# A change to a kernel

A Trainium2 kernel in raw Bass. Each change is traced through the code before it is run; then its result is given, and at the end why.

## The inputs

From the reference program:

~~~python
D_MODEL = 1024
BATCH = 1
SEQ = 512
DEPTH = 1
CHUNK = 64
D_MIX = D_MODEL
D_POOL = D_MIX // 2
D_LRU = D_MIX - D_POOL
POOL_WINDOWS = (2, 4, 8, 16)
POOL_GROUPS = len(POOL_WINDOWS)
POOL_GW = D_POOL // POOL_GROUPS
LRU_HEADS = 8
LRU_HD = D_LRU // LRU_HEADS
CONV_W = 4
LRU_C = 8.0
PEER_HEADS = 8
PEER_NKEYS = 128
PEER_N = PEER_NKEYS * PEER_NKEYS
PEER_DKEY = 256
PEER_TOPK = 16
PEER_BLOCK = 128
LN_EPS = 1e-5
ALPHA = (2.0 * DEPTH) ** 0.25
BETA = (8.0 * DEPTH) ** -0.25
kernel_name = "hybrid_pool_rglru_peer_deepnorm_adaln"
_drawn_inputs = setup_inputs
def setup_inputs(seed: int = 0) -> dict:
    key = jax.random.key(seed)
    ks = jax.random.split(key, 32)
    f32 = jnp.float32
    D = D_MODEL
    L = DEPTH
    def nrm(k, shape, s):
        return jax.random.normal(k, shape, f32) * s
    gate_slots = jnp.repeat(jnp.array([0.0, 0.0, 1.0, 0.0, 0.0, 1.0], f32), D)
    a_c = jax.random.uniform(ks[15], (L, D_LRU), f32, 0.9, 0.999)
    a0 = a_c ** (1.0 / LRU_C)
    return {
        "x": nrm(ks[0], (BATCH, SEQ, D), 1.0),
        "c": nrm(ks[1], (BATCH, D), 1.0),
        "ln0_g": 1.0 + nrm(ks[2], (D,), 0.02),
        "ln0_b": nrm(ks[3], (D,), 0.02),
        "ada_w": nrm(ks[4], (L, D, 6 * D), 0.2 * D ** -0.5),
        "ada_b": gate_slots + nrm(ks[5], (L, 6 * D), 0.02),
        "w_in": nrm(ks[6], (L, D, D_POOL + 2 * D_LRU), D ** -0.5),
        "pool_w": nrm(ks[7], (L, POOL_GROUPS, POOL_GW, POOL_GW), POOL_GW ** -0.5),
        "pool_scale": 1.0 + nrm(ks[8], (L, D_POOL), 0.02),
        "conv_w": nrm(ks[9], (L, CONV_W, 1, D_LRU), CONV_W ** -0.5),
        "conv_b": nrm(ks[10], (L, D_LRU), 0.02),
        "lru_wa": nrm(ks[11], (L, LRU_HEADS, LRU_HD, LRU_HD), LRU_HD ** -0.5),
        "lru_ba": nrm(ks[12], (L, LRU_HEADS, LRU_HD), 0.02),
        "lru_wx": nrm(ks[13], (L, LRU_HEADS, LRU_HD, LRU_HD), LRU_HD ** -0.5),
        "lru_bx": nrm(ks[14], (L, LRU_HEADS, LRU_HD), 0.02),
        "lru_lambda": jnp.log(a0) - jnp.log1p(-a0),
        "w_out": nrm(ks[16], (L, D_MIX, D), BETA * D_MIX ** -0.5),
        "ln1_g": 1.0 + nrm(ks[17], (L, D), 0.02),
        "ln1_b": nrm(ks[18], (L, D), 0.02),
        "peer_wq": nrm(ks[19], (L, D, PEER_HEADS * PEER_DKEY), D ** -0.5),
        "peer_k1": nrm(ks[20], (L, PEER_NKEYS, PEER_DKEY // 2), (PEER_DKEY // 2) ** -0.5),
        "peer_k2": nrm(ks[21], (L, PEER_NKEYS, PEER_DKEY // 2), (PEER_DKEY // 2) ** -0.5),
        "peer_u": nrm(ks[22], (L, PEER_N, D), D ** -0.5),
        "peer_v": nrm(ks[23], (L, PEER_N, D), BETA),
        "ln2_g": 1.0 + nrm(ks[24], (L, D), 0.02),
        "ln2_b": nrm(ks[25], (L, D), 0.02),
    }
def setup_inputs(seed=0):
    import zlib
    import numpy as np
    out = dict(_drawn_inputs(seed))
    spreads = {}
    factors = {'lru_ba': 19.445, 'lru_bx': 5.725, 'ln2_g': 8.167, 'ln2_b': 8.021, 'pool_scale': 2.791}
    for name, (base, spread) in spreads.items():
        noise = np.random.default_rng([zlib.crc32(name.encode()), seed]).standard_normal(out[name].shape)
        drawn = base * np.exp(spread * noise) if base else spread * noise
        out[name] = __import__('jax').numpy.asarray(drawn.astype(out[name].dtype))
    for name, factor in factors.items():
        out[name] = (out[name] * factor).astype(out[name].dtype)
    return out
~~~

## The kernel

This version passes the check below. Parts that the changes do not touch are left out, as marked.

~~~python
from contextlib import ExitStack
import concourse.bass as bass
from concourse import mybir
from concourse.alu_op_type import AluOpType as ALU
F32 = mybir.dt.float32
F32R = mybir.dt.float32r
F16 = mybir.dt.float16
U32 = mybir.dt.uint32
I32 = mybir.dt.int32
ACT = mybir.ActivationFunctionType
AX = mybir.AxisListType
P = 128
D = 1024
KD = D // P
S = 512
TB = S // P
DENSE = TB - 1
SD = DENSE * P
XB = TB - 1
NMOD = 6
# ... lines 21 to 24 left out
DK = 256
NK = 128
K = 16
# ... lines 28 to 42 stand in the diff
CAND_A = 4 * K
CAND = CAND_A + (K - 4) * 4
# ... lines 45 to 51 left out
GT = 2
# ... lines 53 to 57 left out
CLOSE = 2
# ... lines 59 to 63 left out
DH = D // 2
TOK = 2
PAIRS = 4
STEPS = DENSE * 2 * 4
BATCH = PAIRS * TOK
BUFS = 4
STAGE_T = 64
NST = SD // STAGE_T
# ... lines 72 to 74 left out
COLS = {}
_n = 0
for _name, _w in (("c", 8), ("ada_b", 48), ("ln0_g", 8), ("ln0_b", 8), ("ln1_g", 8), ("ln1_b", 8),
                  ("pool_scale", 4), ("conv_b", 4), ("lru_ba", 4), ("lru_bx", 4), ("lam", 4),
                  ("conv_w", 16)):
    COLS[_name] = (_n, _n + _w)
    _n += _w
# ... lines 82 to 89 stand in the diff
Y_BANKS = 7
AT_NATURAL = 1
X_STORE = 5
STORE_PARTS = tuple(slice(a, a + NT // 8) for a in range(0, NT // 2, NT // 8))
# ... lines 94 to 105 left out
    def link(self, ins):
        ins.then_inc(self.sem, 1)
        self.n += 1
        self.eng.wait_ge(self.sem, self.n if self.reg is None else self.reg * self.per + self.n)
def build(nc, x, cols, rows, consts, ada_w, w_in, w_out, wq, pool_w, wa, wx, k1t, k2t, ut, u, v, out):
    ctx = ExitStack()
    with ctx:
        def sb(name, shape, dt=F32):
            return ctx.enter_context(nc.sbuf_tensor(name, shape, dt))
        def sem(name):
            return ctx.enter_context(nc.semaphore(name))
        gates = nc.dram_tensor("gates_dram", [NT // 2, P, NST, 2 * STAGE_T], F32, kind="Internal").ap()
        x_dram = nc.dram_tensor("x_between_dram", [TB, P, D], F32, kind="Internal").ap()
        early = nc.dram_tensor("early_dram", [T_EARLY, P, SD], F32, kind="Internal").ap()
        bank = [ctx.enter_context(nc.psum_tensor(f"bank{i}", [P, 512], F32)) for i in range(8)]
# ... lines 121 to 124 left out
        col = sb("col", [P, NCOLS])
        mod = sb("mod", [P, 48])
# ... lines 127 to 135 left out
        before = ExitStack()
        ARENA = 23552
        wbuf = before.enter_context(nc.sbuf_tensor("wbuf", [P, SLOTS * KD * CHUNK_C], F32))
        arena = before.enter_context(nc.sbuf_tensor("arena", [P, ARENA], F32))
# ... lines 140 to 143 left out
        u_raw = sb("u_raw", [P, RT, KD, P])
# ... lines 145 to 168 left out
        def vec(name, j=None):
            a, b = COLS[name]
            return col[:, a:b] if j is None else col[:, a + j:a + j + 1]
        silu_c = sc[:, 0:8]
        scale1, bias1, scale2, bias2 = (sc[:, 8 * n:8 * n + 8] for n in (1, 2, 3, 4))
# ... lines 174 to 176 left out
        piece_buf = wbuf[:, :].rearrange("p (s k n) -> p s k n", s=SLOTS, k=KD)
        def carve(spec):
            at, got = 0, []
            for shape in spec:
# ... lines 181 to 183 left out
                a = arena[:, at:at + n]
# ... lines 185 to 189 left out
                at += n
            assert at <= ARENA, at
            return got
        AFTER_H = ARENA - 4 * CHUNK_C
# ... lines 194 to 200 stand in the diff
        third_q = w_lo.rearrange("p r s n -> p (r s n)").rearrange("p (w k n) -> p w k n", w=2, k=KD)
        third = v_hi.rearrange("p r s d -> p (r s d)")[:, 0:2 * D].rearrange("p (w k n) -> p w k n", w=2, k=KD)
        part = arena[:, ARENA - 2 * CHUNK_C:].rearrange("p (b n) -> p b n", b=2)
        (qT, sq, keys, e1, e2, wt, vs, s_all, s_val, s_pos, s_posf, cand, c_val, c_idx, dec, eq_a, eq_b,
         pk) = carve(
            [(2, 2, S), (2, 2, S), (2, NK), (TB, PICKS), (TB, PICKS), (TB, PICKS), (TB, PICKS),
# ... lines 207 to 211 left out
        stage = [wbuf[:, KD * CHUNK_C:3 * KD * CHUNK_C].rearrange("p (a b) -> p a b", a=NT), stage_b]
# ... lines 213 to 219 left out
        wT = tail[:, key_words + BUFS * hot_words:key_words + BUFS * hot_words + S]
        iT, wThl = (arena[:, a:a + S].bitcast(F16).rearrange("p (b n t) -> p b n t", n=2, t=BATCH)
                    for a in (ARENA - 2 * S, ARENA - S))
# ... lines 223 to 234 left out
        s_piece = [sem(f"piece_landed{n}") for n in range(SLOTS)]
# ... lines 236 to 265 left out
        s_hhi, s_hlo, s_uhi, s_ulo, s_vhi, s_vlo, s_whi, s_wlo, s_keyof = (
# ... lines 267 to 272 left out
        s_wthi, s_wtlo = sem("weights_hi_ready"), sem("weights_lo_ready")
# ... lines 274 to 276 left out
        s_half = [sem(f"first_half_of_piece_{j}_landed") for j in range(NSPLIT)]
# ... lines 278 to 287 left out
        src = {"ada": ada_w, "win": w_in, "wout": w_out, "wq": wq}
        at_piece = {p: n for n, p in enumerate(PIECES)}
        win_order = [j for name, j in PIECES if name == "win"]
        def piece(name, j):
            return piece_buf[:, SLOT_OF[at_piece[(name, j)]]]
        def wait_piece(eng, name, j):
            n = at_piece[(name, j)]
            eng.wait_ge(s_piece[SLOT_OF[n]], 16 * SLOT_OF[:n + 1].count(SLOT_OF[n]))
        def used_up(n):
            name, j = PIECES[n]
            if name == "ada":
                return (s_modmm if j < NSPLIT else s_part), j + 1
            if name == "win":
                return s_wtlo, 4 * (win_order.index(j) + 1)
            if name == "wout":
                return s_ymm, 2 * TB
            return s_centre, 2 * (j + 1)
        def split_of(n):
            if n == 2:
                return third[:, 0], third[:, 1]
            if n == NZ + 2:
                return third_q[:, 0], third_q[:, 1]
            return u_hi[:, n % 2], u_lo[:, n % 2]
        def weights(n):
            if n < NZ:
                return piece("win", win_order[n // 4])[:, :, n % 4 * P:(n % 4 + 1) * P]
# ... lines 314 to 319 stand in the diff
        block = ctx.enter_context(nc.Block())
        @block.sync
        def _(sp):
            for tb in range(TB):
                sp.dma_start(xt[:, tb, :], x[tb * P:(tb + 1) * P, :]).then_inc(s_x[tb], 16)
            for n, (name, j) in enumerate(PIECES):
                slot = SLOT_OF[n]
                if (name, j) == ("ada", 8):
                    sp.wait_ge(s_lru, 1)
                elif slot in SLOT_OF[:n]:
                    sp.wait_ge(*used_up(max(m for m in range(n) if SLOT_OF[m] == slot)))
# ... lines 331 to 340 stand in the diff
                tile = i * RT + (c + RT)
                sp.wait_ge(s_ulo, i * RT + (c + 1))
# ... lines 343 to 349 left out
            sp.wait_ge(s_wtlo, NZ + 4)
# ... lines 351 to 363 left out
            sp.dma_start(late_ada[0], ada_w[10]).then_inc(s_late[0], 16)
            def store_gates(i, b, pairs, done):
                sp.dma_start(gates[pairs, :, i * 2 + b:i * 2 + b + 1, :].rearrange("g p a n -> p g a n"),
                             stage[b].rearrange("p (g j a) t -> p g a (j t)", j=2, a=1)[:, pairs]
# ... lines 368 to 420 left out
            sp.dma_start(late_ada[1], ada_w[11]).then_inc(s_late[1], 16)
# ... lines 422 to 453 left out
        def _(pool):
            def load_rows(g, b, to=(row_g[:, :], row_b[:, :])):
                for row, name in zip(to, (g, b)):
                    r = ROWS.index(name)
                    pool.dma_start(row, rows[r:r + 1, :].to_broadcast([P, D])).then_inc(s_rows, 16)
            def load_gate_bias(name):
                r = ROWS.index(name)
                pool.dma_start(row_gate[:, :], rows[r:r + 1, :].to_broadcast([P, D])).then_inc(s_gatein, 16)
            for buf in (zp[:, :, 0:PAD_P], pa[:, :, 0:PAD_P], pb[:, :, 0:PAD_P], zx[:, :, 0:PAD_C], wab, wxb):
                pool.memset(buf, 0.0).then_inc(s_zero, 1)
            def affine(n):
# ... lines 465 to 467 left out
                tb, cols_of = n // 2 % TB, slice(n % 2 * 512, n % 2 * 512 + 512)
# ... lines 469 to 471 left out
                else:
                    pool.wait_ge(s_x0mul, n - 2 * TB + 1)
                    pool.tensor_tensor(x_of, x_of, row_b[:, cols_of], ALU.add).then_inc(s_x0, 1)
            def lo_weights(n):
# ... lines 476 to 481 stand in the diff
                for o in range(2):
                    pool.dma_start(dst[64 * o:64 * o + 64, :, 64 * o:64 * o + 64],
                                   w[o::2].rearrange("c i j -> i c j")).then_inc(s_gatew, 16)
            pool.dma_start(pw, pool_w.rearrange("g i j -> i g j")).then_inc(s_gatew, 16)
            load_rows("ln0_g", "ln0_b")
# ... lines 487 to 489 left out
            def centre(h):
                pool.wait_ge(s_hmean, h + 1)
                w = piece("wq", h // 2)[:, :, (h % 2) * DK:(h % 2 + 1) * DK]
                pool.tensor_tensor(w, w, hmean[:, h, :].unsqueeze(2).to_broadcast([P, KD, DK]), ALU.add
                                   ).then_inc(s_centre, 1)
            pool.wait_ge(s_wtlo, NZ)
            for n in range(NZ, NZ + 3):
                lo_weights(n)
# ... lines 498 to 502 left out
            for h in range(1, H):
# ... lines 504 to 507 left out
                if h > 1:
                    lo_weights(NZ + 2 * h)
# ... lines 510 to 517 left out
            pool.wait_ge(s_wtlo, NZ + 2 * H)
# ... lines 519 to 530 left out
            def fetch(n):
                of, k = (u, v_rows)[n // PICKS], n % PICKS
                if n >= NBUF:
                    pool.wait_ge(s_used, n - NBUF + 1)
                pool.indirect_dma_start(row_buf(n), None, of, bass.IndirectOffsetOnAxis(ap=pick_at[:, k:k + 1], axis=0)
# ... lines 536 to 546 left out
        def _(act):
            act.dma_start(col[:, :], cols).then_inc(s_col, 16)
            act.dma_start(cst[:, :], consts).then_inc(s_cst, 16)
            act.wait_ge(s_col, 16)
            act.activation(silu_c, vec("c"), ACT.Silu).then_inc(s_silu, 1)
            act.wait_ge(s_absl, 1)
            act.activation(t4[2], t4[0], ACT.Exp, scale=-1.0).then_inc(s_expl, 1)
            def root_of_variance(nth, tb):
                act.wait_ge(s_aggr, TB * nth + tb + 1)
# ... lines 556 to 568 stand in the diff
                                       bias=bias[:, k:k + 1], scale=scale[:, k:k + 1]).then_inc(s_hfull_a, 1)
            def hi_weights(n):
                if n < 2:
                    act.wait_ge(s_first, 16)
                elif n < NZ:
                    wait_piece(act, "win", win_order[n // 4])
                    if n >= 3:
                        act.wait_ge(s_zmm, 1 if n == 4 else n - 1)
                else:
                    m = n - NZ
# ... lines 579 to 581 left out
                    if m < 2:
                        act.wait_ge(s_zmm, NZ - 1 + m)
# ... lines 584 to 587 left out
            for tb in range(TB):
                act.wait_ge(s_nmean, tb + 1)
# ... lines 590 to 598 stand in the diff
                act.wait_ge(s_zmm, n + 1)
                dst = (zx[:, n % 4, PAD_C:], zp[:, n % 4, PAD_P:], zg[:, n % 4, :])[n // 4]
                act.activation(dst, bank[n % Z_BANKS][:, :], ACT.Gelu_apprx_tanh if n >= 8 else ACT.Copy
                               ).then_inc(s_zev, 1)
            def last_tap(c):
                act.activation(xc[:, c, :], bank[c][:, :], ACT.Identity, bias=vec("conv_b", c),
                               scale=vec("conv_w", 4 * (CONV_W - 1) + c)).then_inc(s_tap, 1)
# ... lines 606 to 618 left out
            for n in range(8):
                c, dst, bias = n // 2, (gr, gi)[n % 2], ("lru_ba", "lru_bx")[n % 2]
                act.wait_ge(s_gmm, n + 1)
                act.activation(dst[:, c, :], bank[BANKS_R[n]][:, :], ACT.Sigmoid, bias=vec(bias, c)).then_inc(s_sig, 1)
            act.wait_ge(s_decay, 1)
            act.wait_ge(s_sig, 8)
            for c in range(4):
                act.activation(decayed[:, c, :], gr[:, c, :], ACT.Exp, scale=decay[:, c:c + 1]).then_inc(s_a, 1)
# ... lines 627 to 633 left out
            for c in range(4):
                act.wait_ge(s_bsq, c + 1)
                act.activation(gi[:, c, :], gi[:, c, :], ACT.Sqrt).then_inc(s_sqrt, 1)
# ... lines 637 to 672 left out
            def scores(h):
                act.wait_ge(s_smm, h + 1)
                if h == H // 2:
                    act.wait_ge(s_wtlo, NZ + H)
# ... lines 677 to 713 left out
            for n, (dst, scale) in enumerate(((i1T, 1.0), (i2T, 1.0), (wT[:, 0:2 * P], GATE_UP),
# ... lines 715 to 717 left out
                made = bank[n][:, src_at]
                if n < 2:
                    made = made.rearrange("p (b t) -> p b t", t=BATCH)
                act.activation(dst[:, 0:SD // BATCH] if n < 2 else dst, made, ACT.Copy, scale=scale).then_inc(s_scev, 1)
# ... lines 722 to 724 left out
            for step in range(STEPS):
# ... lines 726 to 728 left out
                for q in range(4):
                    act.wait_ge(s_scmm, 4 + step * 4 + q + 1)
                    at = step % 4 * 16 + 4 * q
# ... lines 732 to 795 left out
        def _(pe):
            def modulation(j):
                pe.wait_ge(s_part, j + 1)
# ... lines 799 to 817 stand in the diff
                pe.wait_ge(s_ln if stage_of else s_ln0, TB)
                for k in chunks:
                    if stage_of and k == KD // 2:
                        pe.wait_ge(s_ln, TB + 1)
                    if k >= len(banks):
                        pe.wait_ge(s_hlo, base + k - len(banks) + 1)
                    for tb in range(TB):
                        mm = pe.transpose(bank[banks[k % len(banks)]][:, tb * P:(tb + 1) * P],
                                          xt[:, tb, k * P:(k + 1) * P], ident)
                    mm.then_inc(s_tr, 1)
            def thrice(out, k, n, pairs):
                (a_hi, a_lo), (b_hi, b_lo) = pairs
                pe.matmul(out, a_hi, b_lo, start=(k == 0), stop=False)
                pe.matmul(out, a_lo, b_hi, start=False, stop=False)
                return pe.matmul(out, a_hi, b_hi, start=False, stop=(k == n - 1))
# ... lines 833 to 866 stand in the diff
                    if n >= Z_BANKS:
                        pe.wait_ge(s_zev, n - Z_BANKS + 1)
# ... lines 869 to 880 stand in the diff
                if BANKS_R[n] == 2:
                    pe.wait_ge(s_zev, 3)
                    pe.wait_ge(s_tap, 3)
                if BANKS_R[n] in BANKS_R[:n]:
                    pe.wait_ge(s_sig, max(m for m in range(n) if BANKS_R[m] == BANKS_R[n]) + 1)
# ... lines 886 to 893 stand in the diff
                    pe.wait_ge(s_poolev, g - 1)
                pe.matmul(bank[4 + g % 2][:, :], pw[:, g, :], (pa, pb)[g % 2][:, g, PAD_P:],
                          start=True, stop=True).then_inc(s_poolmm, 1)
            wait_piece(pe, "wout", 0)
            wait_piece(pe, "wout", 1)
            def mixer_output(n, chunks):
                if 0 in chunks:
                    if n < Z_BANKS:
                        pe.wait_ge(s_zev, NZ - Z_BANKS + n + 1)
                    if n >= Y_BANKS:
                        pe.wait_ge(s_yres, n - Y_BANKS + 1)
                for k in chunks:
# ... lines 906 to 910 left out
                    mm = pe.matmul(bank[n % Y_BANKS][:, :], y_of[:, (n // 2) * P:(n // 2 + 1) * P],
                                   piece("wout", n % 2)[:, k, :], start=(k == 0), stop=(k == KD - 1))
                if KD - 1 in chunks:
                    mm.then_inc(s_ymm, 1)
# ... lines 915 to 918 left out
            modulation(6)
# ... lines 920 to 935 left out
            pe.wait_ge(s_wtlo, NZ + 2)
            for k in range(KD):
                if k + len(BANKS_X) < KD:
                    transposes(1, BANKS_X, range(k + len(BANKS_X), k + len(BANKS_X) + 1))
                pe.wait_ge(s_hlo, KD + k + 1)
                for half in range(2):
                    mm = query_chunk(0, half, k)
                    if k == KD - 1:
                        mm.then_inc(s_qmm, 1)
            def queries(h):
                for half in range(2):
                    pe.wait_ge(s_wtlo, NZ + 2 * h + half + 1)
                    pe.wait_ge(s_qev, h * 2 + (half - 1))
                    for k in range(KD):
                        mm = query_chunk(h, half, k)
                    mm.then_inc(s_qmm, 1)
            def scores(par, h, first, var_at):
# ... lines 953 to 955 left out
                for tb in range(TB):
                    for half in range(2):
                        at = (tb % 2) * DK + half * NK
                        pe.matmul(bank[(2, 5)[par] + tb // 2][:, at:at + NK],
                                  qT[:, par, half, tb * P:(tb + 1) * P], keys[:, half, :], start=True, stop=True)
                for tb in range(TB):
                    for half in range(2):
                        mm = pe.matmul(bank[4][:, var_at(tb)], sq[:, par, half, tb * P:(tb + 1) * P], mean_col,
                                       start=(half == 0), stop=(half == 1))
                mm.then_inc(s_smm, 1)
# ... lines 966 to 979 left out
            def expert_inputs(i, c, b, free, chunks=range(KD)):
# ... lines 981 to 985 left out
                for k in chunks:
                    if in_parts and k == KD // 2:
                        pe.wait_ge(s_ulo, i * RT + (c + 1))
                    mm = thrice(bank[b][:, 0:SD], k, KD, ((u_hi[:, c % GT, k, :], u_lo[:, c % GT, k, :]),
                                                          (h_hi[:, k, 0:SD], h_lo[:, k, 0:SD])))
                if KD - 1 in chunks:
                    mm.then_inc(s_amm, 1)
# ... lines 993 to 1005 left out
            for n, (m, blocks) in enumerate(((e1, range(DENSE)), (e2, range(DENSE)), (wt, range(2)),
# ... lines 1007 to 1009 left out
                for tb in blocks:
                    mm = pe.transpose(bank[n][:, tb * P:(tb + 1) * P], m[:, tb, :], ident)
                mm.then_inc(s_scmm, 1)
            def scatter(step):
                for q in range(4):
# ... lines 1015 to 1017 left out
                    for t in range(4):
                        pair, at = divmod(4 * (q % 2) + t, TOK)
                        pe.matmul(bank[q][:, t * P:(t + 1) * P], onehot[b][:, 1, pair, :, at],
                                  gate[b][:, 0, pair, :, at], start=True, stop=False)
                        mm = pe.matmul(bank[q][:, t * P:(t + 1) * P], onehot[b][:, 1, pair, :, at],
                                       gate[b][:, 1, pair, :, at], start=False, stop=True)
                    mm.then_inc(s_scmm, 1)
# ... lines 1025 to 1031 left out
            for c in range(T_RANK + T_SCATTER, T_EARLY):
                expert_inputs(0, c, BANKS_SCATTER[c % GT], c - (GT - 1))
                if c == T_RANK + T_SCATTER + AT_NATURAL:
                    pe.wait_ge(s_scev, 4 + SD // 4)
                    for k in range(KD):
                        at = bank[2 + k // 4][:, k % 4 * P:(k % 4 + 1) * P]
                        pe.matmul(at, h_hi[:, k, SD:].bitcast(F32), ident, start=True, stop=False)
                        mm = pe.matmul(at, h_lo[:, k, SD:].bitcast(F32), ident, start=False, stop=True)
                        if k % 4 == 3:
                            mm.then_inc(s_hnmm, 1)
# ... lines 1042 to 1053 left out
            def pair(i, c):
# ... lines 1055 to 1057 left out
                for t in range(DENSE):
                    for half in range(2):
                        for j in range(2):
                            w_of, v_of = pair_of(c % 2, j)
                            mm = values(w_of, v_of, t, half, isinstance(i, int) and i + c + j == 0, False)
                mm.then_inc(s_vmm, 1)
            expert_inputs(0, T_EARLY, BANKS_SCATTER[0], T_EARLY - 1)
            pe.wait_ge(s_hnat, 2)
            for n in range(GATE_ROWS * PER):
                if 3 <= n < 11:
                    pe.wait_ge(s_rowg, 2 + n - 2)
# ... lines 1069 to 1078 left out
            for o in range(OUTS):
                for q in range(CLOSE):
                    for j in range(2):
                        w_of, v_of = pair_of(q, j)
                        mm = values(w_of, v_of, o // 2, o % 2, False, q + j == CLOSE)
                mm.then_inc(s_vmm, 1)
            pe.wait_ge(s_wlo, NGROUP)
            pe.wait_ge(s_vlo, NGROUP)
            for o in range(OUTS):
                pe.wait_ge(s_evict, o + 1)
                for q in range(CLOSE):
                    (wh, wl), (vh, vl) = last_w(q), last_v(q)
                    for j in range(2):
                        mm = values((wh[:, j], wl[:, j]), (vh[:, j], vl[:, j]), o // 2, o % 2, q + j == 0, q + j == CLOSE)
                mm.then_inc(s_vmm, 1)
        @block.vector
        def _(ve):
# ... lines 1096 to 1114 left out
            def partial_modulation(j, chunks=range(KD)):
                if 0 in chunks:
                    if j < NSPLIT:
                        ve.wait_ge(s_half[j], 16)
                    elif j < GATE_PIECES[2]:
                        wait_piece(ve, "ada", j)
                    else:
                        ve.wait_ge(s_late[j - GATE_PIECES[2]], 16)
                    if j >= 2:
                        ve.wait_ge(s_modmm, j - 1)
                src_of = piece("ada", j) if j < GATE_PIECES[2] else late_ada[j - GATE_PIECES[2]]
                end = BY_VECTOR[j] if j < NSPLIT else KD
                for k in chunks:
                    if j < NSPLIT and k == KD // 2:
                        wait_piece(ve, "ada", j)
                    if k == 0:
                        link(ve.tensor_scalar(part[:, j % 2, :], src_of[:, k, :], silu_c[:, k:k + 1],
                                              None, ALU.mult))
                        continue
                    last = ve.scalar_tensor_tensor(out=part[:, j % 2, :], in0=src_of[:, k, :],
                                                   scalar=silu_c[:, k:k + 1], in1=part[:, j % 2, :],
                                                   op0=ALU.mult, op1=ALU.add)
                    if k < end - 1:
                        link(last)
                if end - 1 in chunks:
                    last.then_inc(s_part, 1)
            def add_gate_row():
                ve.wait_ge(s_gatein, 16)
                for b in range(2):
                    j = GATE_PIECES[b]
                    ve.wait_ge(s_modmm, j + 1)
                    part_row = row_gate[:, b * 512:(b + 1) * 512]
                    ve.tensor_tensor(part_row, part_row, bank[GATE_BANKS[j]][:, :], ALU.add).then_inc(s_rowg, 1)
            def read_mod(a, b, pieces):
                ve.wait_ge(s_modmm, pieces)
                o = COLS["ada_b"][0]
                link(ve.tensor_tensor(mod[:, a:b], bank[7][:, a:b], col[:, o + a:o + b], ALU.add))
            def scales(shift, scale, g, b, out_scale, out_bias):
                ve.scalar_tensor_tensor(out=out_scale, in0=mod[:, scale:scale + 8], scalar=1.0, in1=vec(g),
                                        op0=ALU.add, op1=ALU.mult)
                link(ve.scalar_tensor_tensor(out=out_bias, in0=mod[:, scale:scale + 8], scalar=1.0, in1=vec(b),
                                             op0=ALU.add, op1=ALU.mult))
# ... lines 1157 to 1174 stand in the diff
                hi, lo = split_of(n)
                ve.wait_ge(s_wthi, n + 1)
                ve.tensor_tensor(lo, weights(n), hi.bitcast(F32), ALU.subtract).then_inc(s_wtlo, 1)
            ve.wait_ge(s_col, 16)
            lam, (al, m, e, r, z, z2, p) = vec("lam"), t4
# ... lines 1180 to 1182 left out
            def decay_terms(nth):
                if nth == 0:
                    ve.wait_ge(s_expl, 1)
                    link(ve.tensor_scalar(z, e, 2.0, None, ALU.add))
# ... lines 1187 to 1191 left out
                for n in range(17, 1, -2):
                    link(ve.scalar_tensor_tensor(out=p, in0=p, scalar=1.0 / n, in1=z2, op0=ALU.add, op1=ALU.mult))
                link(ve.scalar_tensor_tensor(out=p, in0=p, scalar=1.0, in1=z, op0=ALU.add, op1=ALU.mult))
                link(ve.scalar_tensor_tensor(out=p, in0=p, scalar=2.0, in1=m, op0=ALU.mult, op1=ALU.add))
# ... lines 1196 to 1198 left out
                ve.wait_ge(s_x[tb], 16)
                block_stats(tb)
# ... lines 1201 to 1217 stand in the diff
                        shifted = zx[:, c, PAD_C - CONV_W + 1 + t:PAD_C - CONV_W + 1 + t + S]
                        if t == 0:
                            ve.wait_ge(s_zev, c + 1)
                            ve.wait_ge(s_tap, c + 1)
                        last = ve.scalar_tensor_tensor(out=xc[:, c, :], in0=shifted, scalar=vec("conv_w", 4 * t + c),
                                                       in1=xc[:, c, :], op0=ALU.mult, op1=ALU.add)
                        if t == CONV_W - 2:
                            last.then_inc(s_conv, 1)
                    if t < CONV_W - 2:
                        link(last)
# ... lines 1228 to 1242 stand in the diff
                last = ve.tensor_tensor(xc[:, c, :], gi[:, c, :], xc[:, c, :], ALU.mult)
            link(last)
            for c in range(4):
                ve.wait_ge(s_a, c + 1)
                last = ve.tensor_tensor(gi[:, c, :], decayed[:, c, :], decayed[:, c, :], ALU.mult)
            link(last)
            low_weights_of(8)
            for c in range(4):
                ve.wait_ge(s_th, c + 1)
                ve.scalar_tensor_tensor(out=gi[:, c, :], in0=gi[:, c, :], scalar=1.0, in1=gr[:, c, :],
                                        op0=ALU.add, op1=ALU.mult).then_inc(s_bsq, 1)
            ve.wait_ge(s_zev, 8)
            bufs = (zp, pa, pb, pa, pb)
            def window_sums(n):
                a, b, w = bufs[n], bufs[n + 1], WINDOWS[n]
                link(ve.tensor_tensor(b[:, n:, PAD_P:], a[:, n:, PAD_P:], a[:, n:, PAD_P - w // 2:PAD_P - w // 2 + S],
# ... lines 1259 to 1264 stand in the diff
            link(last)
            low_weights_of(10)
            for c in range(4):
# ... lines 1268 to 1273 stand in the diff
            for g, w in enumerate(WINDOWS):
                last = ve.tensor_tensor(ramp[:, g, :], bufs[g + 1][:, g, PAD_P:2 * PAD_P], inv_count[:, g, :], ALU.mult)
# ... lines 1276 to 1282 left out
                ve.tensor_tensor(bufs[g + 1][:, g, PAD_P:2 * PAD_P], ramp[:, g, :], zp[:, g, PAD_P:2 * PAD_P],
                                 ALU.subtract).then_inc(s_pooly, 1)
# ... lines 1285 to 1291 stand in the diff
                    ve.wait_ge(s_rows, 32)
                link(ve.tensor_tensor(xt[:, tb, :], xt[:, tb, :], row_g[:, :], ALU.mult))
# ... lines 1294 to 1299 stand in the diff
                link(ve.tensor_reduce(hsum[:, h, :], w, AX.X, ALU.add))
                ve.tensor_scalar(hmean[:, h, :], hsum[:, h, :], -1.0 / DK, None, ALU.mult).then_inc(s_hmean, 1)
            def last_residual(half):
# ... lines 1303 to 1310 left out
                link(ve.scalar_tensor_tensor(out=piece_x, in0=piece_x, scalar=ALPHA,
                                             in1=y_gated[:, n % 4, :], op0=ALU.mult, op1=ALU.add))
# ... lines 1313 to 1338 left out
            ve.wait_ge(s_rowg, 2)
# ... lines 1340 to 1375 left out
            def route(h):
# ... lines 1377 to 1406 left out
                ve.tensor_reduce(e2[:, :, h * K:(h + 1) * K], eb, AX.X, ALU.add).then_inc(s_e1e2, 1)
# ... lines 1408 to 1469 left out
            def weigh(c):
# ... lines 1471 to 1473 left out
                made = w_raw[:, c % 2 * 2:c % 2 * 2 + 2, :].rearrange("p j (b t) -> p j b t", b=NST)
                ve.tensor_tensor(made, made, gate_in[:, c % 2].rearrange("p b j t -> p j b t"), ALU.mult).then_inc(s_w, 1)
# ... lines 1476 to 1486 left out
            def picks(count):
                for n in range(done[0], done[0] + count):
# ... lines 1489 to 1501 left out
                    ve.scalar_tensor_tensor(out=picked[:, :], in0=rows_of, scalar=pick_g[:, k:k + 1], in1=picked[:, :],
                                            op0=ALU.mult, op1=ALU.add).then_inc(s_used, 1)
                done[0] += count
            def add_late_gate_block(g):
# ... lines 1506 to 1508 left out
                ve.tensor_tensor(part_row, part_row, bank[BANKS_SCATTER[g % 2]][:, SD:], ALU.add).then_inc(s_rowg, 1)
# ... lines 1510 to 1548 left out
            def gate_values(j):
                ve.wait_ge(s_v[j], 16 * (NGROUP // 2))
                ve.wait_ge(s_rowg, 10)
# ... lines 1552 to 1609 left out
            for tb in range(DENSE):
                for half in range(2):
# ... lines 1612 to 1614 left out
                    link(ve.tensor_tensor(piece_x, piece_x, bank[o][:, :], ALU.add))
# ... lines 1616 to 1620 left out
def constants():
    import numpy as np
    a = np.zeros((P, NCONST), np.float32)
    a[:, C_ID:C_ID + P] = np.eye(P)
    a[:, C_IOTA:C_IOTA + P] = np.arange(P)
# ... lines 1626 to 1632 left out
def kernel(x, c, ln0_g, ln0_b, ada_w, ada_b, w_in, pool_w, pool_scale, conv_w, conv_b,
           lru_wa, lru_ba, lru_wx, lru_bx, lru_lambda, w_out, ln1_g, ln1_b,
           peer_wq, peer_k1, peer_k2, peer_u, peer_v, ln2_g, ln2_b):
    import numpy as np
    import concourse.bacc as bacc
    from concourse.bass_utils import run_bass_kernel_spmd
    def chunks(a):
        return np.asarray(a).reshape(-1, P).T
# ... lines 1641 to 1653 stand in the diff
        "ut": np.asarray(peer_u)[0].reshape(NGROUP, GT, P, KD, P).transpose(1, 0, 4, 3, 2).reshape(NT, P, KD, P),
        "v": np.asarray(peer_v)[0].reshape(NT, P, D),
    }
    arrays = {n: np.ascontiguousarray(a) for n, a in arrays.items()}
    nc = bacc.Bacc("TRN2", target_bir_lowering=False, num_devices=1)
    ins = {n: nc.dram_tensor(n + "_dram", a.shape, F32, kind="ExternalInput").ap() for n, a in arrays.items()}
    out = nc.dram_tensor("out_dram", (S, D), F32, kind="ExternalOutput").ap()
    build(nc, *(ins[n] for n in ("x", "cols", "rows", "consts", "ada_w", "w_in", "w_out", "wq", "pool_w",
                                 "wa", "wx", "k1t", "k2t", "ut", "u", "v")), out)
    r = run_bass_kernel_spmd(nc, [{n + "_dram": a for n, a in arrays.items()}], core_ids=[0])
    return r.results[0]["out_dram"].reshape(1, S, D)
~~~

## The check

Each version is built for the chip and then run in the instruction-level simulator with its race detector on. The run must end, and the outputs must be finite and agree with the reference within bounds. A version can fail by a data race, a semaphore race, a deadlock, NaN or inf, wrong values, a read of memory that it has not written, or a refusal by the build. The simulator fills memory that was never written with NaN and refuses most reads of bytes that still belong to an earlier tile.

## Change 1, to the kernel above

~~~diff
--- before.py
+++ after.py
@@ -28,15 +28,18 @@
 PICKS = H * K
 CHUNK_C = 512
 PIECES, SLOT_OF = zip(
-    (("ada", 0), 0), (("ada", 1), 1), (("ada", 2), 2), (("ada", 3), 3),
-    (("win", 1), 0), (("win", 0), 1), (("ada", 4), 2), (("ada", 5), 3), (("win", 2), 2), (("ada", 6), 3),
-    (("wout", 0), 1), (("ada", 7), 3), (("wout", 1), 2), (("ada", 8), 0), (("ada", 9), 3),
-    (("wq", 0), 0), (("wq", 1), 3), (("wq", 2), 1), (("wq", 3), 2))
-BY_VECTOR = (6, 6, 6, 6)
+    (("ada", 0), 0), (("win", 1), 1), (("ada", 1), 2), (("ada", 2), 3), (("ada", 3), 0),
+    (("win", 0), 2), (("win", 2), 3), (("ada", 4), 0), (("ada", 5), 0), (("wout", 0), 2), (("ada", 6), 0),
+    (("wout", 1), 3), (("ada", 8), 1), (("ada", 7), 0), (("ada", 9), 0),
+    (("wq", 0), 1), (("wq", 1), 0), (("wq", 2), 2), (("wq", 3), 3))
+BY_VECTOR = (4, 4, 4, 4)
+PER_PIECE = 2
+MOD_BANKS = (7, 6, 7, 6)
+BY_VECTOR_FULL = (6,)
 NSPLIT = len(BY_VECTOR)
 MOD_UPPER = 64
 SPARE_N = 3 * P
-SPARE_FIRST, SPARE_Z, SPARE_Q = 8, 2, 3
+SPARE_FIRST, SPARE_Q = 8, 3
 GATE_PIECES = (4, 5, 10, 11)
 GATE_BANKS = {4: 6, 5: 5}
 SLOTS = 4
@@ -82,8 +85,8 @@
 NCOLS = _n
 ROWS = ("ln0_g", "ln0_b", "ln1_g", "ln1_b", "ln2_g", "ln2_b", "gate1_b", "gate2_b")
 FIN_PARTS = ((slice(0, D),),) * (DENSE - 1) + ((slice(0, D // 2), slice(D // 2, D)),) + ((slice(0, D),),)
+BANKS_H0 = (2, 3, 4, 5)
 BANKS_X = (2, 3, 4, 5, 6)
-Z_LEAD = 4
 BANKS_R = (4, 5, 6, 2, 4, 5, 6, 4)
 NZ = 12
 Z_BANKS = 4
@@ -194,7 +197,7 @@
         zg, zp, zx, pa, pb, xc, pw = carve(
             [(4, S), (NG, PAD_P + S), (4, PAD_C + S), (NG, PAD_P + S), (NG, PAD_P + S), (4, S), (NG, P)])
         _, wab, wxb = carve([(AFTER_H,), (4, P), (4, P)])
-        gi, decayed = (wbuf[:, n * 4 * S:(n + 1) * 4 * S].rearrange("p (c n) -> p c n", c=4) for n in range(2))
+        gi, decayed = (wbuf[:, (n + 2) * 4 * S:(n + 3) * 4 * S].rearrange("p (c n) -> p c n", c=4) for n in range(2))
         gr = zx[:, :, PAD_C:]
         y_pool, y_lru, y_gated = zp[:, :, PAD_P:], zg, pb[:, :, PAD_P:]
         h_full = pa[:, :, PAD_P:]
@@ -314,6 +317,10 @@
             h, half = divmod(n - NZ, 2)
             at = (h % 2) * DK + half * P
             return piece("wq", h // 2)[:, :, at:at + P]
+        def full_by_vector(stage_of, k):
+            return k % 2 == 0 if stage_of else k in BY_VECTOR_FULL
+        def mod_columns(a):
+            return a.rearrange("p (w k) -> p w k", w=2)
         def of_batch(tables, n):
             return (tables[:, n:n + 1].rearrange("p b n (q t) -> p (b n) q t", q=PAIRS).unsqueeze(3)
                     .to_broadcast([P, 2, PAIRS, P, TOK]))
@@ -331,10 +338,12 @@
                 if name == "ada" and j < NSPLIT:
                     sp.dma_start(piece_buf[:, slot, 0:KD // 2], src[name][j][:, 0:KD // 2]).then_inc(s_half[j], 16)
                     sp.dma_start(piece_buf[:, slot, KD // 2:], src[name][j][:, KD // 2:]).then_inc(s_piece[slot], 16)
+                    if j == NSPLIT - 1:
+                        m, of = SLOT_OF[at_piece[("win", win_order[0])]], src["win"][win_order[0]]
+                        sp.dma_start(piece_buf[:, m, :, 2 * P:], of[:, :, 2 * P:]).then_inc(s_piece[m], 16)
                     continue
                 if (name, j) == ("win", win_order[0]):
                     sp.dma_start(piece_buf[:, slot, :, 0:2 * P], src[name][j][:, :, 0:2 * P]).then_inc(s_first, 16)
-                    sp.dma_start(piece_buf[:, slot, :, 2 * P:], src[name][j][:, :, 2 * P:]).then_inc(s_piece[slot], 16)
                     continue
                 sp.dma_start(piece_buf[:, slot], src[name][j]).then_inc(s_piece[slot], 16)
             def load_u(i, c):
@@ -476,6 +485,8 @@
                 hi, lo = split_of(n)
                 pool.wait_ge(s_wthi, n + 1)
                 pool.tensor_tensor(lo, weights(n), hi.bitcast(F32), ALU.subtract).then_inc(s_wtlo, 1)
+            for n in range(2):
+                lo_weights(n)
             pool.wait_ge(s_piece[0], 32)
             pool.wait_ge(s_zero, 6)
             for dst, w in ((wab, wa), (wxb, wx)):
@@ -556,13 +567,13 @@
                 act.activation(sd[:, tb:tb + 1], mv[:, tb, 1:2], ACT.Sqrt, bias=eps).then_inc(s_sd, 1)
             def modulate(stage_of, banks, scale, bias, chunks=range(KD)):
                 base = KD * stage_of
-                act.wait_ge(s_sc, stage_of + 1)
                 for k in chunks:
+                    act.wait_ge(s_sc, NSPLIT + 1 if stage_of else k // PER_PIECE + 1)
                     act.wait_ge(s_tr, base + k + 1)
                     made = bank[banks[k % len(banks)]][:, :]
                     act.activation(h_hi[:, k, :], made, ACT.Identity,
                                    bias=bias[:, k:k + 1], scale=scale[:, k:k + 1]).then_inc(s_hhi, 1)
-                    if k % 2:
+                    if not full_by_vector(stage_of, k):
                         if base + k >= 4:
                             act.wait_ge(s_hlo, base + k - 3)
                         act.activation(h_full[:, k % 4, :], made, ACT.Identity,
@@ -590,9 +601,8 @@
                 act.activation(xt[:, tb, :], xt[:, tb, :], ACT.Identity, bias=nmean[:, tb:tb + 1],
                                scale=rstd[:, tb:tb + 1]).then_inc(s_ln0, 1)
             hi_weights(0)
-            modulate(0, BANKS_X, scale1, bias1, range(Z_LEAD))
             hi_weights(1)
-            modulate(0, BANKS_X, scale1, bias1, range(Z_LEAD, KD))
+            modulate(0, BANKS_H0, scale1, bias1)
             hi_weights(2)
             act.wait_ge(s_zero, 4)
             def evict(n):
@@ -799,19 +809,24 @@
                 if j in GATE_PIECES:
                     mm = pe.matmul(bank[GATE_BANKS[j]][:, :], ones, part[:, j % 2, :], start=True, stop=True)
                 else:
-                    at = 4 * j + (MOD_UPPER if j < NSPLIT else 0)
                     for m in range(4):
-                        mm = pe.matmul(bank[7][:, at + m:at + m + 1], part[:, j % 2, m * P:(m + 1) * P],
+                        b, at = (MOD_BANKS[j], MOD_UPPER + mod_at(j, m)) if j < NSPLIT else (7, 4 * j + m)
+                        mm = pe.matmul(bank[b][:, at:at + 1], part[:, j % 2, m * P:(m + 1) * P],
                                        ones[:, 0:1], start=True, stop=True)
                 mm.then_inc(s_modmm, 1)
+            def mod_at(j, m):
+                return m // PER_PIECE * KD + j * PER_PIECE + m % PER_PIECE
             def spare(count, b):
                 for _ in range(count):
                     pe.matmul(bank[b][:, 0:SPARE_N], ones, cst[:, 0:SPARE_N], start=True, stop=True)
             def upper_modulation(j):
                 wait_piece(pe, "ada", j)
+                if j >= 2:
+                    pe.wait_ge(s_sc, j - 1)
                 for m in range(4):
+                    at = mod_at(j, m)
                     for k in range(BY_VECTOR[j], KD):
-                        pe.matmul(bank[7][:, 4 * j + m:4 * j + m + 1], piece("ada", j)[:, k, m * P:(m + 1) * P],
+                        pe.matmul(bank[MOD_BANKS[j]][:, at:at + 1], piece("ada", j)[:, k, m * P:(m + 1) * P],
                                   silu_c[:, k:k + 1], start=(k == BY_VECTOR[j]), stop=(k == KD - 1))
             def transposes(stage_of, banks, chunks=range(KD)):
                 base = KD * stage_of
@@ -833,34 +848,29 @@
             pe.wait_ge(s_cst, 16)
             spare(SPARE_FIRST, 0)
             pe.wait_ge(s_silu, 1)
-            upper_modulation(0)
-            transposes(0, BANKS_X, range(len(BANKS_X)))
-            modulation(0)
-            upper_modulation(1)
-            modulation(1)
-            upper_modulation(2)
-            modulation(2)
-            upper_modulation(3)
-            modulation(3)
-            spare(SPARE_Z, 0)
             def z_chunk(n, k):
                 w_hi_of, w_lo_of = split_of(n)
                 mm = thrice(bank[n % Z_BANKS][:, :], k, KD, ((w_hi_of[:, k, :], w_lo_of[:, k, :]),
                                                              (h_hi[:, k, :], h_lo[:, k, :])))
                 if k == KD - 1:
                     mm.then_inc(s_zmm, 1)
-            pe.wait_ge(s_wtlo, 1)
-            for k in range(KD):
-                if k + len(BANKS_X) < KD:
-                    transposes(0, BANKS_X, range(k + len(BANKS_X), k + len(BANKS_X) + 1))
-                pe.wait_ge(s_hlo, k + 1)
-                z_chunk(0, k)
-                if k == Z_LEAD:
-                    pe.wait_ge(s_wtlo, 2)
-                if k >= Z_LEAD:
-                    z_chunk(1, k - Z_LEAD)
-            for k in range(KD - Z_LEAD, KD):
-                z_chunk(1, k)
+            def first_z(j):
+                for n in range(2):
+                    pe.wait_ge(s_wtlo, n + 1)
+                    for k in range(PER_PIECE * j, PER_PIECE * j + PER_PIECE):
+                        pe.wait_ge(s_hlo, k + 1)
+                        z_chunk(n, k)
+            upper_modulation(0)
+            transposes(0, BANKS_H0, range(2))
+            modulation(0)
+            transposes(0, BANKS_H0, range(2, len(BANKS_H0)))
+            for j in range(1, NSPLIT):
+                upper_modulation(j)
+                modulation(j)
+                first_z(j - 1)
+                if len(BANKS_H0) + PER_PIECE * (j - 1) < KD:
+                    transposes(0, BANKS_H0, range(len(BANKS_H0) + PER_PIECE * (j - 1), len(BANKS_H0) + PER_PIECE * j))
+            first_z(NSPLIT - 1)
             def z_tiles(a, b):
                 for n in range(a, b):
                     pe.wait_ge(s_wtlo, n + 1)
@@ -869,12 +879,8 @@
                         pe.wait_ge(s_tap, min(n - Z_BANKS + 1, 4))
                     for k in range(KD):
                         z_chunk(n, k)
-            z_tiles(2, 5)
-            modulation(4)
-            modulation(5)
-            z_tiles(5, 6)
+            z_tiles(2, 6)
             pe.wait_ge(s_gatew, 80)
-            pe.wait_ge(s_rowg, 2)
             for n in range(8):
                 c = n // 2
                 pe.wait_ge(s_conv, c + 1)
@@ -886,8 +892,12 @@
                 pe.matmul(bank[BANKS_R[n]][:, :], (wab, wxb)[n % 2][:, c, :], xc[:, c, :], start=True, stop=True
                           ).then_inc(s_gmm, 1)
             pe.wait_ge(s_sig, BANKS_R.index(2) + 1)
-            z_tiles(6, NZ)
+            z_tiles(6, 10)
             pe.wait_ge(s_sig, 8)
+            modulation(4)
+            modulation(5)
+            z_tiles(10, NZ)
+            pe.wait_ge(s_rowg, 2)
             for g in range(NG):
                 pe.wait_ge(s_pooly, g + 1)
                 if g >= 2:
@@ -1157,18 +1167,19 @@
                 ve.tensor_tensor(out_bias, out_bias, mod[:, shift:shift + 8], ALU.add).then_inc(s_sc, 1)
             def low_input(stage_of, banks, scale, bias, chunks=range(KD)):
                 base = KD * stage_of
-                ve.wait_ge(s_sc, stage_of + 1)
                 for k in chunks:
+                    ve.wait_ge(s_sc, NSPLIT + 1 if stage_of else k // PER_PIECE + 1)
                     full = h_full[:, k % 4, :]
+                    made_before = [full_by_vector(*divmod(m, KD)) for m in range(base + k + 1)]
                     ve.wait_ge(s_hhi, base + k + 1)
-                    if k % 2 == 0:
+                    if full_by_vector(stage_of, k):
                         if base + k >= 4:
                             ve.wait_ge(s_hlo, base + k - 3)
                         ve.tensor_scalar(full, bank[banks[k % len(banks)]][:, :], scale[:, k:k + 1],
                                          bias[:, k:k + 1], ALU.mult, ALU.add).then_inc(s_hfull_v, 1)
-                        ve.wait_ge(s_hfull_v, (base + k) // 2 + 1)
+                        ve.wait_ge(s_hfull_v, made_before.count(True))
                     else:
-                        ve.wait_ge(s_hfull_a, (base + k) // 2 + 1)
+                        ve.wait_ge(s_hfull_a, made_before.count(False))
                     ve.tensor_tensor(h_lo[:, k, :], full, h_hi[:, k, :].bitcast(F32), ALU.subtract
                                      ).then_inc(s_hlo, 1)
             def low_weights_of(n):
@@ -1201,17 +1212,28 @@
             for tb in range(TB):
                 mean_times_rstd(tb)
             ve.wait_ge(s_silu, 1)
-            for j in range(4):
+            def piece_scales(j):
+                ve.wait_ge(s_modmm, j + 1)
+                o, at = COLS["ada_b"][0], slice(PER_PIECE * j, PER_PIECE * j + PER_PIECE)
+                made = mod_columns(mod[:, 0:2 * KD])[:, :, at]
+                of = bank[MOD_BANKS[j]]
+                link(ve.tensor_tensor(made, mod_columns(of[:, 0:2 * KD])[:, :, at],
+                                      mod_columns(col[:, o:o + 2 * KD])[:, :, at], ALU.add))
+                link(ve.tensor_tensor(made, made, mod_columns(of[:, MOD_UPPER:MOD_UPPER + 2 * KD])[:, :, at], ALU.add))
+                ve.scalar_tensor_tensor(out=scale1[:, at], in0=made[:, 1], scalar=1.0, in1=vec("ln0_g")[:, at],
+                                        op0=ALU.add, op1=ALU.mult)
+                link(ve.scalar_tensor_tensor(out=bias1[:, at], in0=made[:, 1], scalar=1.0, in1=vec("ln0_b")[:, at],
+                                             op0=ALU.add, op1=ALU.mult))
+                ve.tensor_tensor(bias1[:, at], bias1[:, at], made[:, 0], ALU.add).then_inc(s_sc, 1)
+            partial_modulation(0, range(BY_VECTOR[0]))
+            piece_scales(0)
+            for j in range(1, NSPLIT):
                 partial_modulation(j, range(BY_VECTOR[j]))
-            read_mod(0, 16, 4)
-            link(ve.tensor_tensor(mod[:, 0:16], mod[:, 0:16], bank[7][:, MOD_UPPER:MOD_UPPER + 16], ALU.add))
-            scales(0, 8, "ln0_g", "ln0_b", scale1, bias1)
-            low_weights_of(0)
-            low_input(0, BANKS_X, scale1, bias1, range(Z_LEAD))
-            low_weights_of(1)
-            low_input(0, BANKS_X, scale1, bias1, range(Z_LEAD, KD))
+                low_input(0, BANKS_H0, scale1, bias1, range(PER_PIECE * (j - 1), PER_PIECE * j))
+                piece_scales(j)
+            low_input(0, BANKS_H0, scale1, bias1, range(PER_PIECE * (NSPLIT - 1), KD))
+            ve.wait_ge(s_wtlo, 2)
             low_weights_of(2)
-            partial_modulation(4)
             def convolve(channels):
                 for t in range(CONV_W - 1):
                     for c in channels:
@@ -1228,15 +1250,13 @@
             ve.wait_ge(s_zero, 6)
             low_weights_of(3)
             low_weights_of(4)
-            partial_modulation(5)
             convolve((0, 1))
             low_weights_of(5)
             convolve((2, 3))
             low_weights_of(6)
-            add_gate_row()
             decay_terms(0)
             decay_terms(1)
-            partial_modulation(6)
+            partial_modulation(4)
             low_weights_of(7)
             for c in range(4):
                 ve.wait_ge(s_sig, 2 * c + 2)
@@ -1259,6 +1279,7 @@
                                       ALU.add))
             window_sums(0)
             low_weights_of(9)
+            partial_modulation(5)
             for c in range(4):
                 ve.wait_ge(s_sqrt, c + 1)
                 last = ve.tensor_tensor(gi[:, c, :], gi[:, c, :], xc[:, c, :], ALU.mult)
@@ -1268,6 +1289,7 @@
                 last = ve.tensor_tensor_scan(gr[:, c, :], decayed[:, c, :], gi[:, c, :], 0.0, ALU.mult, ALU.add)
             link(last)
             low_weights_of(11)
+            add_gate_row()
             window_sums(1)
             window_sums(2)
             window_sums(3)
@@ -1285,7 +1307,7 @@
             for c in range(4):
                 ve.wait_ge(s_zev, NZ - 4 + c + 1)
                 ve.tensor_tensor(y_lru[:, c, :], gr[:, c, :], zg[:, c, :], ALU.mult).then_inc(s_lru, 1)
-            partial_modulation(7)
+            partial_modulation(6)
             def affine(tb):
                 if tb == 0:
                     ve.wait_ge(s_tr, KD)
@@ -1294,6 +1316,7 @@
                 ve.tensor_tensor(xt[:, tb, :], xt[:, tb, :], row_b[:, :], ALU.add).then_inc(s_x0, 1)
             affine(0)
             affine(1)
+            partial_modulation(7)
             def head_mean(h):
                 wait_piece(ve, "wq", h // 2)
                 w = piece("wq", h // 2)[:, :, h % 2 * DK:(h % 2 + 1) * DK]
@@ -1641,13 +1664,17 @@
     def pieces(w):
         w = np.asarray(w).reshape(KD, P, -1, CHUNK_C)
         return np.ascontiguousarray(w.transpose(2, 1, 0, 3))
+    def pairs(w):
+        w = np.asarray(w)
+        first = np.asarray(w[:, 0:2 * D]).reshape(D, 2, NSPLIT, CHUNK_C // 2).transpose(0, 2, 1, 3).reshape(D, 2 * D)
+        return np.concatenate([first, w[:, 2 * D:]], axis=1)
     cols = np.concatenate([chunks(a) for a in (
         c, ada_b, ln0_g, ln0_b, ln1_g, ln1_b, pool_scale, conv_b, lru_ba, lru_bx, lru_lambda, conv_w)], axis=1)
     rows = np.stack([np.asarray(a).reshape(D) for a in (
         ln0_g, ln0_b, ln1_g, ln1_b, ln2_g, ln2_b, np.asarray(ada_b)[0, 2 * D:3 * D], np.asarray(ada_b)[0, 5 * D:])])
     arrays = {
         "x": np.asarray(x)[0], "cols": cols, "rows": rows, "consts": constants(),
-        "ada_w": pieces(ada_w), "w_in": pieces(w_in), "w_out": pieces(w_out), "wq": pieces(peer_wq),
+        "ada_w": pieces(pairs(np.asarray(ada_w).reshape(D, NMOD * D))), "w_in": pieces(w_in), "w_out": pieces(w_out), "wq": pieces(peer_wq),
         "pool_w": np.asarray(pool_w)[0], "wa": np.asarray(lru_wa)[0], "wx": np.asarray(lru_wx)[0],
         "k1t": np.asarray(peer_k1)[0].T, "k2t": np.asarray(peer_k2)[0].T,
         "u": np.asarray(peer_u)[0],
~~~

### Trace

1. The hunks, in order.
 - `PIECES`/`SLOT_OF`: new load order and slots. `BY_VECTOR` goes from 6 to 4; `MOD_BANKS=(7,6,7,6)`; `SPARE_Z` goes.
 - `BANKS_H0=(2,3,4,5)` replaces `BANKS_X` in stage 0; `Z_LEAD` goes.
 - `gi`, `decayed` move inside `wbuf`.
 - `full_by_vector` and `mod_columns` are added.
 - SP: the second part of the first win piece is issued after ada 3.
 - Pool: `lo_weights(0)`, `lo_weights(1)`.
 - ACT: `modulate` waits on `s_sc` per pair of chunks.
 - PE: `mod_at`, `first_z`, and modulation 4 and 5 after z tile 9; the `s_rowg` wait moves later.
 - Vector: `piece_scales`, new counts in `low_input`, moved `partial_modulation` and `add_gate_row`.
 - Host: `pairs` permutes the first 2048 columns of `ada_w`.

2. Slots. By index: 0 ada0/s0, 1 win1/s1, 2 ada1/s2, 3 ada2/s3, 4 ada3/s0, 5 win0/s2, 6 win2/s3, 7 ada4/s0, 8 ada5/s0, 9 wout0/s2, 10 ada6/s0, 11 wout1/s3, 12 ada8/s1, 13 ada7/s0, 14 ada9/s0, then wq0/s1, wq1/s0, wq2/s2, wq3/s3. ada3 waits `s_modmm` 1, win0 waits 2, win2 waits 3, ada4 waits 4. Each modulation follows its `upper_modulation` on PE and waits `s_part` for vector's reads, so the overwritten slot has been read.

3. Does the reordered first win piece break a count? SP loads columns 0:256 with `s_first`. After ada3 it loads 256:512 with `s_piece[1]`, and `wait_piece("win",1)` asks for 16 on slot 1. ada8 later asks for 32. The halves are disjoint. Tiles 0 and 1 read only columns 0:256, behind `s_first`; tile 2 waits for the piece. Pool's `s_piece[0]` wait of 32 now means ada0 plus ada3, and ada3 needs `s_modmm` 1, which needs no gate weight. No cycle there.

4. `gi`/`decayed`: a slot is 8·512 = 4096 words. The new ranges are 4096:6144 and 6144:8192, exactly slot 1. Its earlier data is win1, read for tiles 0 to 3. Sigmoid into `gi` waits `s_gmm`, and PE reached that only after `z_tiles(2,6)` waited for `s_wtlo` up to 6. The next owner is ada8, which waits `s_lru` 1, after the scan. The explicit `("ada", 8)` test now guards the right slot.

5. Pool's low weights: `hi_weights(0)` and `(1)` on ACT increment `s_wthi`; Pool waits n+1 and subtracts from SBUF only, legal for it. Vector has `ve.wait_ge(s_wtlo, 2)` before its tile 2, so the shared semaphore's counts 1 and 2 belong to Pool alone. hi/lo reuse: tile 3 uses buffer 1 after `s_zmm` 2, tile 4 buffer 0 after `s_zmm` 1. `first_z(3)` finishes tile 0, then tile 1, in that order.

6. Modulation columns: `mod_at(j,m)` = m//2·8 + 2j + m%2. Piece 0 writes 0,1,8,9; piece 3 writes 6,7,14,15. `pairs` reshapes to (D,2,4,256) and swaps, so piece j holds 256 shift then 256 scale columns. `made[:,0]` is shift, `made[:,1]` scale, and `col` keeps its old order. Every PSUM column read in `piece_scales` was written, at `at` and at 64+`at`. Each tensor_tensor has at most one PSUM input, as the Trainium skill requires of VectorE.

7. Can PE write a bank while vector reads it? Piece 0 is read from bank 7 while piece 1 goes to bank 6. `upper_modulation(2)` waits `s_sc` 1, and `upper_modulation(3)` waits `s_sc` 2; each is the last reader of that bank. After piece 3, bank 6 is next written by gate matmul n=2, past `first_z(3)`, which needs `s_hlo` 8, itself after `piece_scales(3)`. By the PSUM page, `first_mm` clears the bank's bits but keeps data; each accumulation of k=4..7 closes before the next start there, so nothing accumulates onto cleared bits.

8. The interleaved start.
 - PE: upper 0, transposes 0,1, modulation 0, transposes 2,3; then for j=1 modulation 1, z chunks 0,1, transposes 4,5; for j=2 modulation 2, chunks 2,3, transposes 6,7; for j=3 modulation 3, chunks 4,5; last 6,7.
 - Vector: partial 0, scales 0; partial 1, low 0,1, scales 1; partial 2, low 2,3, scales 2; partial 3, low 4,5, scales 3, low 6,7.
 - Scales 2 needs modulation 2, which is past chunks 0,1 needing `s_hlo` 2, already produced. Low 4,5 needs transposes 4,5, behind the same 2. Scales 3 needs chunks 2,3, `s_hlo` 4, produced. Transposes 6,7 wait `s_hlo` 3 and 4.
 - ACT takes `hi_weights(1)` before `modulate`, so Pool's tile 1 is not blocked. The order is acyclic.
 - Tiles 0 and 1 accumulate in separate banks 0 and 1, each started at k=0.

9. Counts in `low_input`: in stage 0 only k=6 is full by vector. k=5 waits `s_hfull_a` 6, k=6 waits `s_hfull_v` 1, k=7 waits `s_hfull_a` 7. Stage 1, k=0 waits `s_hfull_v` 2; k=1 waits `s_hfull_a` 8. ACT increments under the negated test, so they agree. `h_full[k%4]` is reused behind `s_hlo` base+k-3. `s_sc` totals 4 in stage 0, and stage 1 waits 5.

10. Partial and gate pieces. Partial 4 waits `s_piece[0]` 48 and `s_modmm` 3; ada5 then loads on `s_part` 5. Partial 5 waits 64 and `s_modmm` 4. Modulation 4 and 5 write banks 6 and 5 after `s_sig` 8, so the sigmoid reads are done. Tile 10 needs `s_wtlo` 11, which comes after partial 5 on vector; tile 9 needs only 10, before it. `add_gate_row` after low 11 waits `s_modmm` 6. PE's `s_rowg` 2 now precedes the pool matmuls in banks 4 and 5; z tiles 10 and 11 use banks 2 and 3. Partial 6 waits `s_modmm` 5 and partial 7 waits 6, with ada7 counting 96. No cycle shows.

11. Could ACT's left-out order deadlock with modulations between tiles 9 and 10? In the old kernel tile 10 already needed low 10, after `s_sqrt`. ACT therefore could not have waited for `s_zmm` 11 ahead of what vector needs before partial 5. That closes it without the unseen lines.

12. Fixed regions of `wbuf` later. `stage[0]` spans slots 1 and 2, formerly wq2 and wq3, now wq0 and wq2, which are read no later than before. The definitions of `late_ada`, `stage_b` and `tail` are left out, and so are the lines after `sp.wait_ge(s_wtlo, NZ + 4)` and what ACT writes after `s_wtlo` NZ+H. NZ+4 frees wq0, now slot 1 where it was 0. If one of those regions is a literal slot 0 or 3, it would meet live wq1 or wq3. The printed lines do not show that, so it stays a risk and no finding.

13. Forecast: no fault is shown in the printed lines. The riskiest new access is vector's piecewise PSUM read beside PE's writes, closed by `pe.wait_ge(s_sc, j - 1)` and the alternating banks. The open risk is an unseen buffer aliasing a moved wq slot, which would appear as a data race. A pass is expected.

Verdict before the run: it passes the check (chance of passing: 70 in 100).

### Result

The version failed with a data race.

~~~text
RaceCondition: Single-core race (core 0)
WRITE(u_raw) without proper synchronization with prior op READ(wbuf) which is Pool instruction #31, but this WRITE is only synchronized with Pool instructions through #30. The current op is SDMA packets on HWDGE queue of SP (qSPDynamicHW) engines 0,1,2,3,4,5,6,7,8,9,10,11,12,13,14,15 (#28 on engine 0).
Prior Instruction I-642 :  PL TensorTensor wait:S[weights_hi_ready]>=17 out=[dt.float32r@u_lo_set:[[2048, 128], [1, 1024]]] in=[dt.float32@wbuf_set:[[16384, 128], [512, 8], [1, 128]], dt.float32@u_hi_set:[[2048, 128], [1, 1024]]] op=AluOpType.subtract  update:S[weights_lo_ready]++1
Current Instruction I-96 :  SP DMACopy wait:S[weights_lo_ready]>=16 out=[dt.float32@u_raw_set:[[4096, 128], [1, 1024]]] in=[dt.float32@ut_dram_set:[[1024, 128], [1, 1024]]] queue=qSPDynamicHW mode=Copy oob_is_err=True cce_op=AluOpType.bypass single_packet=False ant_dge_precooked=True  update:S[u_landed0]+=16
~~~

## Trying a fix

Step 12's risk: Pool's `weights_hi_ready` 17 reads `wq1`, while `weights_lo_ready` 16 frees only `wq0`; `u_raw` likely overlays slot 0. Restore all final `wq` slots by one renumbering, with `gi`, `decayed` and Pool's slot count following; `NZ+H` likely guards slot 3.

~~~diff
--- before.py
+++ after.py
@@ -29,8 +29,8 @@
 CHUNK_C = 512
 PIECES, SLOT_OF = zip(
-    (("ada", 0), 0), (("win", 1), 1), (("ada", 1), 2), (("ada", 2), 3), (("ada", 3), 0),
-    (("win", 0), 2), (("win", 2), 3), (("ada", 4), 0), (("ada", 5), 0), (("wout", 0), 2), (("ada", 6), 0),
-    (("wout", 1), 3), (("ada", 8), 1), (("ada", 7), 0), (("ada", 9), 0),
-    (("wq", 0), 1), (("wq", 1), 0), (("wq", 2), 2), (("wq", 3), 3))
+    (("ada", 0), 3), (("win", 1), 0), (("ada", 1), 1), (("ada", 2), 2), (("ada", 3), 3),
+    (("win", 0), 1), (("win", 2), 2), (("ada", 4), 3), (("ada", 5), 3), (("wout", 0), 1), (("ada", 6), 3),
+    (("wout", 1), 2), (("ada", 8), 0), (("ada", 7), 3), (("ada", 9), 3),
+    (("wq", 0), 0), (("wq", 1), 3), (("wq", 2), 1), (("wq", 3), 2))
 BY_VECTOR = (4, 4, 4, 4)
 PER_PIECE = 2
@@ -198,5 +198,5 @@
             [(4, S), (NG, PAD_P + S), (4, PAD_C + S), (NG, PAD_P + S), (NG, PAD_P + S), (4, S), (NG, P)])
         _, wab, wxb = carve([(AFTER_H,), (4, P), (4, P)])
-        gi, decayed = (wbuf[:, (n + 2) * 4 * S:(n + 3) * 4 * S].rearrange("p (c n) -> p c n", c=4) for n in range(2))
+        gi, decayed = (wbuf[:, n * 4 * S:(n + 1) * 4 * S].rearrange("p (c n) -> p c n", c=4) for n in range(2))
         gr = zx[:, :, PAD_C:]
         y_pool, y_lru, y_gated = zp[:, :, PAD_P:], zg, pb[:, :, PAD_P:]
@@ -488,5 +488,5 @@
             for n in range(2):
                 lo_weights(n)
-            pool.wait_ge(s_piece[0], 32)
+            pool.wait_ge(s_piece[3], 32)
             pool.wait_ge(s_zero, 6)
             for dst, w in ((wab, wa), (wxb, wx)):
~~~

The renumbering keeps every load's order, predecessor and wait, so no new cycle arises among the pieces. `wq0` again lies in slot 0 and is finished at `NZ + 4`; `wq1` is back in slot 3. `gi` and `decayed` follow `win1` into slot 0 ahead of `ada8`, and Pool still waits for `ada0` and `ada3`. A literal slot in a left-out line, or a later fault not yet reached, remains possible; a pass is likely. Chance of passing: 82 in 100.

The patched version passed the check.

The pass confirms that a consistent renumbering removes the race; no chip ran the patched version. It cures the fault, since the unchanged wait again frees the slot it was written for. The change's slot numbers are given up, and with them the move of `gi` and `decayed` to slot 1; its load order and its grouping of pieces by slot stay. The message shows that the `u_raw` tile overlaps bytes of `wq1`, which that version kept in slot 0. How far `u_raw` reaches, and that `NZ+H` guards slot 3, are guesses at left-out lines. No run tested the Pool wait or any other hunk alone.

## Why change 1 failed

By the code and the message, a write into reused memory has to be ordered after the last read of the bytes that it overwrites. Before the change `(("wq", 0), 0)` made `sp.wait_ge(s_wtlo, NZ + 4)` count slot 0's last tile; the change put `wq1` there, and a wait on a bare count does not follow the piece. A chip could be harmed too: the DMA may start at 16 and replace query weights not yet read (not run).

The trace in hindsight. Step 12 came within one inference of the fault. It wrote "NZ+4 frees wq0, now slot 1 where it was 0", then "it stays a risk and no finding", and step 13 forecast a pass.

The printed lines narrow where such a write could land. Among the wq pieces, that wait in the earlier kernel released only slot 0, so a write into `wbuf` that relied on it could safely land only there. `u_raw`, allocated after the stack named `before`, was a candidate, and `load_u` is SP's loader for the u tiles. `piece("wq", h // 2)` shows wq1 being read through low-weight count 20, four past the wait.

Step 12 listed `late_ada`, `stage_b` and `tail` as possible overlaps and left out `u_raw`. Steps 2, 4, 9 and 10 hold, but step 2 checked only loads into slots, not what later takes over a slot's bytes. The patched version settles step 12's risk by returning each wq piece to its earlier slot.

To carry over. When a change renumbers which buffer slot holds which piece, recheck each literal wait count that frees a slot for later reuse, including tensors that may be allocated over the same memory, against the last read of the piece now in that slot.
